# A change to a kernel

A Trainium2 kernel in Tile. Each change is traced through the code before it is run; then its result is given, and at the end why.

## The inputs

From the reference program:

~~~python
D_MODEL = 1024
BATCH = 1
SEQ = 256
DEPTH = 2
PLE_DIM = 256
D_FF = 2752
M_HEADS = 4
M_HEAD_DIM = 256
M_WIDTH = M_HEADS * M_HEAD_DIM
M_CHUNK = 64
CONV_K = 4
A_Q_HEADS = 16
A_KV_HEADS = 4
A_HEAD_DIM = 64
A_GROUP = A_Q_HEADS // A_KV_HEADS
A_WIDTH = A_Q_HEADS * A_HEAD_DIM
A_KV_WIDTH = A_KV_HEADS * A_HEAD_DIM
WINDOW = 128
A_BLOCK = 128
EPS = 1e-6
N_IN = 4 * M_WIDTH + 2 * M_HEADS + A_WIDTH + 2 * A_KV_WIDTH + 2 * D_MODEL
kernel_name = "hybrid_mlstm_swa_macaron_ple"
_drawn_inputs = setup_inputs
def setup_inputs(seed: int = 0) -> dict:
    key = jax.random.key(seed)
    ks = jax.random.split(key, 32)
    def w(k, fan_in, fan_out, scale=1.0):
        return jax.random.normal(k, (DEPTH, fan_in, fan_out), jnp.float32) * (scale * fan_in ** -0.5)
    def gain(k, n):
        return 1.0 + 0.05 * jax.random.normal(k, (DEPTH, n), jnp.float32)
    f_bias = jnp.linspace(3.0, 6.0, M_HEADS, dtype=jnp.float32)[None, :] + 0.1 * jax.random.normal(ks[10], (DEPTH, M_HEADS), jnp.float32)
    return {
        "x": jax.random.normal(ks[0], (BATCH, SEQ, D_MODEL), jnp.float32),
        "p": jax.random.normal(ks[1], (DEPTH, BATCH, SEQ, PLE_DIM), jnp.float32),
        "ffn1_norm": gain(ks[2], D_MODEL),
        "ffn1_w_gate": w(ks[3], D_MODEL, D_FF),
        "ffn1_w_up": w(ks[4], D_MODEL, D_FF),
        "ffn1_w_down": w(ks[5], D_FF, D_MODEL, 0.5),
        "mix_norm": gain(ks[6], D_MODEL),
        "w_in": w(ks[7], D_MODEL, N_IN),
        "m_conv_w": jax.random.normal(ks[8], (DEPTH, CONV_K, 2 * M_WIDTH), jnp.float32) * (CONV_K ** -0.5),
        "m_conv_b": 0.02 * jax.random.normal(ks[9], (DEPTH, 2 * M_WIDTH), jnp.float32),
        "m_igate_b": 0.1 * jax.random.normal(ks[11], (DEPTH, M_HEADS), jnp.float32),
        "m_fgate_b": f_bias,
        "m_out_norm": gain(ks[12], M_WIDTH),
        "a_q_norm": gain(ks[13], A_HEAD_DIM),
        "a_k_norm": gain(ks[14], A_HEAD_DIM),
        "a_sinks": 0.5 * jax.random.normal(ks[15], (DEPTH, A_Q_HEADS), jnp.float32),
        "w_branch_m": w(ks[16], M_WIDTH, D_MODEL),
        "w_branch_a": w(ks[17], A_WIDTH, D_MODEL),
        "w_out": w(ks[18], D_MODEL, D_MODEL, 0.5),
        "ffn2_norm": gain(ks[19], D_MODEL),
        "ffn2_w_gate": w(ks[20], D_MODEL, D_FF),
        "ffn2_w_up": w(ks[21], D_MODEL, D_FF),
        "ffn2_w_down": w(ks[22], D_FF, D_MODEL, 0.5),
        "ple_norm": gain(ks[23], D_MODEL),
        "ple_gate_w": w(ks[24], D_MODEL, D_MODEL),
        "ple_proj_w": w(ks[25], PLE_DIM, D_MODEL, 0.5),
    }
def setup_inputs(seed=0):
    import zlib
    import numpy as np
    out = dict(_drawn_inputs(seed))
    spreads = {}
    factors = {'ffn1_norm': 3.786,
     'mix_norm': 3.174,
     'm_conv_b': 46.192,
     'm_igate_b': 200.0,
     'm_out_norm': 5.676,
     'a_q_norm': 8.0,
     'a_k_norm': 8.0,
     'a_sinks': 56.852,
     'ffn2_norm': 4.157,
     'ple_norm': 37.663}
    for name, (base, spread) in spreads.items():
        noise = np.random.default_rng([zlib.crc32(name.encode()), seed]).standard_normal(out[name].shape)
        drawn = base * np.exp(spread * noise) if base else spread * noise
        out[name] = __import__('jax').numpy.asarray(drawn.astype(out[name].dtype))
    for name, factor in factors.items():
        out[name] = (out[name] * factor).astype(out[name].dtype)
    return out
~~~

## The kernel

This version passes the check below.

~~~python
from contextlib import ExitStack
import concourse.bass as bass
import concourse.tile as tile
from concourse import mybir
from concourse.masks import make_identity
from concourse._compat import with_exitstack
F32 = mybir.dt.float32
F32R = mybir.dt.float32r
BF16 = mybir.dt.bfloat16
AF = mybir.ActivationFunctionType
ALU = mybir.AluOpType
AX = mybir.AxisListType
PSUM = bass.MemoryType.PSUM
P = 128
D = 1024
T = 256
NT = T // P
KT = D // P
DEPTH = 2
F = 2752
NB = 512
HU, QU = 2048, 1024
MH = 4
MD = 256
AQ, AKV, AG, AD = 16, 4, 4, 64
EPS = 1e-6
NEG = -1e30
LATE = 6
VW = MD + 2
SLOT = MH * VW
C_V, C_O, C_IF, C_AQ, C_AKV, C_GM, C_GA = 2048, 3072, 4096, 4104, 5128, 5640, 6664
class Trunk:
    def __init__(self, ctx, tc, a, out):
        self.tc, self.nc, self.a, self.out = tc, tc.nc, a, out
        pool = lambda name, bufs, **k: ctx.enter_context(tc.tile_pool(name=name, bufs=bufs, **k))
        self.const = pool("const", 1)
        self.rawp = pool("raw", 2)
        self.wp = pool("w", 9)
        self.slots = pool("slots", 17)
        self.tmp = pool("tmp", 4)
        self.gp = pool("g", 1)
        self.sc = pool("sc", 5)
        self.small = pool("small", 6)
        self.mmp = pool("mm", 5, space=PSUM)
        self.aux = pool("aux", 3, space=PSUM)
        self.n = 0
        self.jobs, self.bg = [], []
        self.consts()
    def name(self, base):
        self.n += 1
        return f"{base}{self.n}"
    def job(self, load, run, needs=()):
        self.jobs.append((load, run, needs))
    def drive(self):
        ready = self.jobs[0][0]()
        for i, (_, run, needs) in enumerate(self.jobs):
            loaded, ready = ready, None
            for chain in needs:
                self.finish(chain)
            for step, _ in enumerate(run(loaded)):
                if step == 1 and i + 1 < len(self.jobs):
                    ready = self.jobs[i + 1][0]()
                for chain in list(self.bg):
                    self.advance(chain)
            if ready is None and i + 1 < len(self.jobs):
                ready = self.jobs[i + 1][0]()
        for chain in list(self.bg):
            self.finish(chain)
    def advance(self, chain):
        if next(chain[0], self) is self and chain in self.bg:
            self.bg.remove(chain)
    def finish(self, chain):
        while chain in self.bg:
            self.advance(chain)
    def later(self, chain):
        self.bg.append([chain])
        return self.bg[-1]
    def defer(self, fn, *args, steps=1):
        def chain():
            for _ in range(steps):
                yield
            fn(*args)
        return self.later(chain())
    def slot(self, base, dtype=F32):
        return self.slots.tile([P, SLOT], dtype, tag="S", name=self.name(base))
    def temp(self, base, dtype=F32):
        return self.tmp.tile([P, D], dtype, tag="T", name=self.name(base))
    def scr(self, base, dtype=F32):
        return self.sc.tile([P, NB], dtype, tag="sc", name=self.name(base))
    def col(self, base, n=1):
        return self.small.tile([P, n], F32, tag=f"c{n}", name=self.name(base))
    def bank(self, base, dtype=F32):
        return self.mmp.tile([P, NB], dtype, tag="mm", name=self.name(base))
    def abank(self, base, dtype=F32):
        return self.aux.tile([P, NB], dtype, tag="aux", name=self.name(base))
    def consts(self):
        nc, c = self.nc, self.const
        self.ident = c.tile([P, P], F32, name="ident")
        make_identity(nc, self.ident)
        self.identb = c.tile([P, P], BF16, name="identb")
        nc.vector.tensor_copy(self.identb, self.ident)
        self.mhalf = c.tile([P, 32], F32, name="mhalf")
        nc.vector.memset(self.mhalf, -0.5)
        self.h = [c.tile([P, D], F32, name=f"h{t}") for t in range(NT)]
        self.ones = c.tile([MH, P], F32, name="ones")
        nc.vector.memset(self.ones, 1.0)
        def mask(out, base, step, channel):
            nc.gpsimd.memset(out, 0.0)
            nc.gpsimd.affine_select(out=out, in_=out, compare_op=ALU.is_ge, fill=NEG, base=base,
                                    pattern=[[step, P]], channel_multiplier=channel)
        self.mask_st = c.tile([P, P], BF16, name="mask_st")
        mask(self.mask_st, 0, 1, -1)
        self.band = c.tile([P, 2 * P], BF16, name="band")
        mask(self.band[:, :P], -1, 1, -1)
        mask(self.band[:, P:], 0, -1, 1)
    def stream(self, *srcs):
        nc = self.nc
        _, k, n = srcs[0].shape
        raw = self.rawp.tile([P, HU], F32, tag="raw", name=self.name("raw"))
        p0 = 0
        for src in srcs:
            p = src.shape[0]
            nc.sync.dma_start(raw[p0 : p0 + p, : k * n].rearrange("p (k n) -> p k n", k=k), src)
            p0 += p
        run = QU // n
        return [self.parts(raw, i * n, min(run, k - i), n) for i in range(0, k, run)]
    def parts(self, raw, c0, k, n, p=slice(0, P)):
        nc = self.nc
        wh = self.wp.tile([P, QU], F32R, tag="wh", name=self.name("wh"))[:, : k * n]
        wl = self.wp.tile([P, QU], F32R, tag="wl", name=self.name("wl"))[:, : k * n]
        src = raw[p, c0 : c0 + k * n]
        nc.scalar.copy(wh[p], src)
        nc.vector.tensor_tensor(wl[p], src, wh[p].bitcast(F32), op=ALU.subtract)
        return tuple(x.rearrange("p (k n) -> p k n", k=k) for x in (wh, wl))
    def unit(self, w, c0, n=NB):
        src = w[:, c0 : c0 + n].rearrange("(k p) n -> p k n", p=P)
        k = min(KT, HU // n)
        return self.numbered(sum((self.stream(src[:, i : i + k, :]) for i in range(0, KT, k)), []))
    def pair(self, w, c0):
        return [self.unit(w, c0), self.unit(w, c0 + NB)]
    @staticmethod
    def numbered(parts):
        k0, out = 0, []
        for wh, wl in parts:
            out.append((k0, wh, wl))
            k0 += wh.shape[1]
        return out
    def mm3(self, ps, xh, xl, wh, wl, start, stop):
        mm = self.nc.tensor.matmul
        mm(ps, xh, wh, start=start, stop=False)
        mm(ps, xh, wl, start=False, stop=False)
        mm(ps, xl, wh, start=False, stop=stop)
    def project(self, unit, xT, t, base):
        xh, xl = xT
        n = unit[0][1].shape[2]
        ps = self.bank(base)[:, :n]
        tok = slice(t * P, (t + 1) * P)
        for k0, wh, wl in unit:
            for k in range(wh.shape[1]):
                self.mm3(ps, xh(k0 + k, tok), xl(k0 + k, tok), wh[:, k, :], wl[:, k, :],
                         k0 + k == 0, k0 + k == KT - 1)
        return ps
    def projections(self, xT, base, use):
        def run(units):
            for t in range(NT):
                for n, unit in enumerate(units):
                    use(n, t, self.project(unit, xT, t, base))
                    yield
        return run
    def split(self, hi, lo, src):
        self.nc.scalar.copy(hi, src)
        self.nc.vector.tensor_tensor(lo, src, hi.bitcast(F32), op=ALU.subtract)
    def transposes(self, src, n):
        ps = self.abank("tp")
        for j in range(n):
            self.nc.tensor.transpose(ps[:, j * P : (j + 1) * P], src[:, j * P : (j + 1) * P], self.ident)
        return ps[:, : n * P].rearrange("p (j t) -> p j t", j=n)
    def to_T(self, src, xT, k0, t, n=4):
        ps = self.transposes(src, n)
        tok = slice(t * P, (t + 1) * P)
        self.split(xT[0](k0, tok, n), xT[1](k0, tok, n), ps)
    def new_T(self, base, nk=KT):
        def part():
            tiles = [self.slot(base, F32R)[:, : 4 * T].rearrange("p (k t) -> p k t", k=4) for _ in range(0, nk, 4)]
            return lambda k, tok=slice(0, T), n=None, p=slice(0, P): (
                tiles[k // 4][p, k % 4, tok] if n is None else tiles[k // 4][p, k % 4 : k % 4 + n, tok])
        return part(), part()
    def gain(self, vec):
        g = self.gp.tile([P, D], F32, tag="g", name=self.name("g"))
        self.nc.sync.dma_start(g, vec[None, :].to_broadcast([P, D]))
        return g
    def sumsq(self, t, n, ss):
        junk = self.scr("sq")
        self.nc.scalar.activation(junk, self.h[t][:, n * NB : (n + 1) * NB], AF.Square, scale=1.0 / 32.0,
                                  accum_out=ss[:, n : n + 1])
    def power(self, out, x):
        self.nc.gpsimd.tensor_tensor(out, x, self.mhalf[:, : x.shape[-1]], op=ALU.pow)
    def norm(self, t, ss, g, xT):
        nc = self.nc
        ms, r = self.col("ms"), self.col("r")
        nc.vector.scalar_tensor_tensor(ms, ss[:, 0:1], EPS, ss[:, 1:2], op0=ALU.add, op1=ALU.add)
        self.power(r, ms)
        for n in range(2):
            xn = self.scr("xn")
            s = slice(n * NB, (n + 1) * NB)
            nc.vector.scalar_tensor_tensor(xn, self.h[t][:, s], r, g[:, s], op0=ALU.mult, op1=ALU.mult)
            yield_to = self.defer(self.to_T, xn, xT, n * 4, t)
        return yield_to
    def sink(self, scale, following):
        nc, ssq, g = self.nc, {}, []
        def prepare():
            if following is not None:
                g.append(self.gain(following[0]))
        def then(n, t, y):
            hv = self.h[t][:, n * NB : (n + 1) * NB]
            nc.vector.scalar_tensor_tensor(hv, y, scale, hv, op0=ALU.mult, op1=ALU.add)
            if following is None:
                nc.sync.dma_start(self.out[0, t * P : (t + 1) * P, n * NB : (n + 1) * NB], hv)
                return
            if n == 0:
                ssq[t] = self.col("ss", 2)
            self.sumsq(t, n, ssq[t])
            if n == 1:
                self.norm(t, ssq[t], g[0], following[1])
        return prepare, then
    def ffn(self, xT, wg, wu, wd, sink):
        nc = self.nc
        prepare, then = sink
        nk = (F + P - 1) // P
        rest = F - (nk - 1) * P
        low = slice(P - rest, P)
        hT = self.new_T("hid", nk)
        def to_last(hid, k0, t):
            ps = self.abank("tp")
            nc.tensor.transpose(ps[:, :P], hid[:, :P], self.ident)
            nc.tensor.transpose(ps[:, P : 2 * P], hid[:, rest:], self.ident)
            tok = slice(t * P, (t + 1) * P)
            self.split(hT[0](k0, tok), hT[1](k0, tok), ps[:, :P])
            self.split(hT[0](k0 + 1, tok, p=low), hT[1](k0 + 1, tok, p=low), ps[low, P : 2 * P])
        def chunk(c0):
            n = min(NB, F - c0)
            def run(units):
                for t in range(NT):
                    pg = self.project(units[0], xT, t, "pg")
                    sg, hid = self.scr("sg")[:, :n], self.scr("hd")[:, :n]
                    nc.scalar.activation(sg, pg, AF.Silu)
                    yield
                    pu = self.project(units[1], xT, t, "pu")
                    nc.vector.tensor_tensor(hid, sg, pu, op=ALU.mult)
                    if n == NB:
                        self.defer(self.to_T, hid, hT, c0 // P, t)
                    else:
                        self.defer(to_last, hid, c0 // P, t)
                    yield
            self.job(lambda: [self.unit(wg, c0, n), self.unit(wu, c0, n)], run)
        for c0 in range(0, F, NB):
            chunk(c0)
        acc = {}
        def tile_mm(t, n, k, part):
            wh, wl = part
            if k == 0:
                acc[t, n] = self.bank("dn")
            q = slice(0, P) if k < nk - 1 else low
            tok, s = slice(t * P, (t + 1) * P), slice(n * NB, (n + 1) * NB)
            self.mm3(acc[t, n], hT[0](k, tok, p=q), hT[1](k, tok, p=q), wh[q, 0, s], wl[q, 0, s], k == 0, k == nk - 1)
        def rows(k0):
            if k0 + 2 < nk:
                return self.stream(wd[k0 * P : (k0 + 2) * P, :].rearrange("(k p) n -> p k n", p=P))
            raw = self.rawp.tile([P, HU], F32, tag="raw", name=self.name("raw"))
            nc.sync.dma_start(raw[:, :D], wd[k0 * P : (k0 + 1) * P, :])
            nc.sync.dma_start(raw[low, D:], wd[(k0 + 1) * P :, :])
            return [self.parts(raw, 0, 1, D), self.parts(raw, D, 1, D, low)]
        def early(k0):
            def run(parts):
                for i, part in enumerate(parts):
                    for t in range(NT):
                        for n in range(2):
                            tile_mm(t, n, k0 + i, part)
                    yield
            self.job(lambda: rows(k0), run)
        late = nk - LATE
        for k0 in range(0, late, 2):
            early(k0)
        def load():
            prepare()
            return sum((rows(k0) for k0 in range(late, nk, 2)), [])
        def run(parts):
            for t in range(NT):
                for n in range(2):
                    for i, part in enumerate(parts):
                        tile_mm(t, n, late + i, part)
                    then(n, t, acc[t, n])
                    yield
        self.job(load, run)
    def ple(self, l, xT, sink):
        nc, a = self.nc, self.a
        prepare, then = sink
        pT = self.new_T("pT", 2)
        def load():
            prepare()
            for t in range(NT):
                pt = self.scr("p")[:, :256]
                nc.sync.dma_start(pt, a["p"][l, 0, t * P : (t + 1) * P, :])
                self.to_T(pt, pT, 0, t, 2)
            wp = self.stream(a["ple_proj_w"][l].rearrange("(k p) n -> p k n", p=P))
            return wp, self.pair(a["ple_gate_w"][l], 0)
        def run(loaded):
            wp, units = loaded
            for t in range(NT):
                tok = slice(t * P, (t + 1) * P)
                pp = []
                for n in range(2):
                    s = slice(n * NB, (n + 1) * NB)
                    pp.append(self.bank("pp"))
                    for k in range(2):
                        self.mm3(pp[n], pT[0](k, tok), pT[1](k, tok), wp[k][0][:, 0, s], wp[k][1][:, 0, s],
                                 k == 0, k == 1)
                for n in range(2):
                    pg = self.project(units[n], xT, t, "pg")
                    sg = self.scr("sg")
                    nc.scalar.activation(sg, pg, AF.Sigmoid)
                    nc.vector.tensor_tensor(sg, sg, pp[n], op=ALU.mult)
                    then(n, t, sg)
                    yield
        self.job(load, run)
    def mix(self, l, xT, sink):
        nc, a = self.nc, self.a
        w_in = a["w_in"][l]
        prepare, then = sink
        half = lambda n: slice(n * NB, (n + 1) * NB)
        att, rec = Swa(self, l), Mlstm(self, l, xT)
        def first():
            self.per_feature(l)
            return self.pair(w_in, C_AQ)
        self.job(first, self.projections(xT, "q", att.queries))
        def keys(loaded):
            for t in range(NT):
                att.keys(t, self.project(loaded[0], xT, t, "kv"))
                yield
            chain.append(self.later(att.run()))
            rec.log_gates(loaded[1])
            yield
        chain = []
        self.job(lambda: (self.unit(w_in, C_AKV), rec.gate_weights(w_in)), keys)
        self.job(lambda: self.pair(w_in, C_V), self.projections(xT, "v", rec.values))
        ga, og, gm = [], rec.og, []
        def gate(c0, out, gain=None):
            g = []
            def load():
                out.extend(self.slot("gate") for _ in range(NT))
                if gain is not None:
                    g.append(self.gain(gain))
                return self.pair(w_in, c0)
            def use(n, t, ps):
                o = out[t][:, half(n)]
                nc.scalar.activation(o, ps, AF.Sigmoid)
                if g:
                    nc.vector.tensor_tensor(o, o, g[0][:, half(n)], op=ALU.mult)
            self.job(load, self.projections(xT, "gt", use))
        gate(C_GA, ga)
        gate(C_O, og, a["m_out_norm"][l])
        wa = a["w_branch_a"][l].rearrange("(b g j d) n -> g d b j n", b=2, g=2, j=4)
        def load_a():
            return [self.numbered(sum((self.stream(*[wa[g, :, b, :, half(n)] for g in range(2)]) for b in range(2)), []))
                    for n in range(2)]
        def use_a(n, t, ps):
            o = ga[t][:, half(n)]
            nc.vector.tensor_tensor(o, o, ps, op=ALU.mult)
        self.job(load_a, self.projections(att.haT, "ya", use_a), chain)
        for hp in range(MH // 2):
            for part in range(2):
                rec.qk_job(w_in, part, hp)
        gate(C_GM, gm)
        mT = self.new_T("mT")
        def use_m(n, t, ps):
            mg = self.scr("mg")
            nc.vector.tensor_tensor(mg, gm[t][:, half(n)], ps, op=ALU.mult)
            nc.vector.tensor_tensor(mg, mg, ga[t][:, half(n)], op=ALU.add)
            self.defer(self.to_T, mg, mT, n * 4, t)
        self.job(lambda: self.pair(a["w_branch_m"][l], 0), self.projections(rec.hmT, "ym", use_m), rec.chains)
        def load_o():
            prepare()
            return self.pair(a["w_out"][l], 0)
        self.job(load_o, self.projections(mT, "yo", then))
    def per_feature(self, l):
        nc, a = self.nc, self.a
        nc_t = 2 * D // P
        rows = self.scr("rows")[:, :P]
        n = 5 * nc_t
        nc.sync.dma_start(rows[: 4 * nc_t], a["m_conv_w"][l].rearrange("k (c p) -> (k c) p", p=P))
        nc.sync.dma_start(rows[4 * nc_t : n], a["m_conv_b"][l].rearrange("(c p) -> c p", p=P))
        for i, key in enumerate(("a_q_norm", "a_k_norm")):
            for g in range(2):
                nc.sync.dma_start(rows[n + i : n + i + 1, g * AD : (g + 1) * AD], a[key][l][None, :])
        ps = self.abank("tp")
        nc.tensor.transpose(ps[:, : n + 2], rows[: n + 2], self.ident[: n + 2, : n + 2])
        cols = self.small.tile([P, n + 2], F32, tag="feat", bufs=2, name=self.name("feat"))
        nc.vector.tensor_copy(cols, ps[:, : n + 2])
        self.conv_w = lambda k, c: cols[:, k * nc_t + c : k * nc_t + c + 1]
        self.gq, self.gk = cols[:, n : n + 1], cols[:, n + 1 : n + 2]
    def run(self, stages=None):
        nc, a = self.nc, self.a
        plan = []
        for l in range(DEPTH):
            f = lambda i, l=l: (lambda xT, sink: self.ffn(xT, a[f"ffn{i}_w_gate"][l], a[f"ffn{i}_w_up"][l],
                                                     a[f"ffn{i}_w_down"][l], sink))
            plan += [(a["ffn1_norm"][l], f(1), 0.5),
                     (a["mix_norm"][l], lambda xT, sink, l=l: self.mix(l, xT, sink), 1.0),
                     (a["ffn2_norm"][l], f(2), 0.5),
                     (a["ple_norm"][l], lambda xT, sink, l=l: self.ple(l, xT, sink), 1.0)]
        if stages is not None:
            plan = [plan[i] for i in stages]
        xT = self.new_T("uT")
        for t in range(NT):
            nc.sync.dma_start(self.h[t], a["x"][0, t * P : (t + 1) * P, :])
        g = self.gain(plan[0][0])
        for t in range(NT):
            ss = self.col("ss", 2)
            for n in range(2):
                self.sumsq(t, n, ss)
            self.finish(self.norm(t, ss, g, xT))
        for chain in list(self.bg):
            self.finish(chain)
        for i, (_, block, scale) in enumerate(plan):
            following = None
            if i + 1 < len(plan):
                following = (plan[i + 1][0], self.new_T("uT"))
            block(xT, self.sink(scale, following))
            xT = following and following[1]
        self.drive()
class Mlstm:
    def __init__(self, tr, l, xT):
        self.tr, self.nc, self.l, self.xT = tr, tr.nc, l, xT
        self.og, self.v, self.chains = [], {}, []
        self.hmT = tr.new_T("hmT")
        self.q = {}
    def gate_weights(self, w_in):
        tr, nc = self.tr, self.nc
        raw = tr.small.tile([P, KT, 2 * MH], F32, tag="wif", bufs=1, name=tr.name("wif"))
        nc.sync.dma_start(raw, w_in[:, C_IF : C_IF + 2 * MH].rearrange("(k p) n -> p k n", p=P))
        w = [tr.slot("wif", F32R)[:, : KT * P].rearrange("p (k n) -> p k n", k=KT) for _ in range(2)]
        for x in w:
            nc.gpsimd.memset(x.bitcast(F32), 0.0)
        for i in range(2):
            o = (slice(None), slice(None), slice(32 * i, 32 * i + MH))
            tr.split(w[0][o], w[1][o], raw[:, :, i * MH : (i + 1) * MH])
        self.bias = []
        for key in ("m_igate_b", "m_fgate_b"):
            b = tr.small.tile([MH, 1], F32, tag=key, bufs=2, name=tr.name(key))
            nc.sync.dma_start(b, tr.a[key][self.l][:, None])
            self.bias.append(b)
        return w
    def log_gates(self, w):
        tr, nc = self.tr, self.nc
        ps = tr.abank("if")[:, :T]
        for k in range(KT):
            tr.mm3(ps, w[0][:, k, :], w[1][:, k, :], self.xT[0](k), self.xT[1](k), k == 0, k == KT - 1)
        G = [tr.scr("gates")[:MH].rearrange("h (r t) -> h r t", r=2) for _ in range(3)]
        I, LF, Fs, A, M, m = (G[r // 2][:, r % 2, :] for r in range(6))
        e, a0x = A, I[:, :P]
        nM = tr.small.tile([MH, T + P], F32, tag="nM", bufs=1, name=tr.name("nM"))
        nc.vector.tensor_scalar(I, ps[:MH], self.bias[0], None, op0=ALU.add)
        nc.scalar.copy(LF, ps[32 : 32 + MH])
        nc.vector.tensor_scalar(LF, LF, self.bias[1], None, op0=ALU.add)
        nc.vector.scalar_tensor_tensor(e, LF, -1.0, LF, op0=ALU.mult, op1=ALU.max)
        nc.scalar.activation(e, e, AF.Exp, scale=-1.0)
        nc.scalar.activation(e, e, AF.Ln, bias=1.0)
        nc.vector.scalar_tensor_tensor(LF, LF, 0.0, e, op0=ALU.min, op1=ALU.subtract)
        blk = [slice(b * P, (b + 1) * P) for b in range(NT)]
        for b in blk:
            nc.vector.tensor_tensor_scan(Fs[:, b], tr.ones, LF[:, b], 0.0, op0=ALU.mult, op1=ALU.add)
        nc.vector.tensor_tensor(A, I, Fs, op=ALU.subtract)
        nc.vector.tensor_tensor_scan(M[:, blk[0]], tr.ones, A[:, blk[0]], 0.0, op0=ALU.mult, op1=ALU.max)
        nc.vector.tensor_tensor(m[:, blk[0]], Fs[:, blk[0]], M[:, blk[0]], op=ALU.add)
        nc.vector.tensor_tensor_scan(M[:, blk[1]], tr.ones, A[:, blk[1]], m[:, P - 1 : P], op0=ALU.mult, op1=ALU.max)
        nc.vector.tensor_tensor(m[:, blk[1]], Fs[:, blk[1]], M[:, blk[1]], op=ALU.add)
        nc.vector.tensor_scalar(a0x, A[:, blk[0]], Fs[:, P - 1 : P], None, op0=ALU.add)
        nc.vector.tensor_scalar(nM[:, :T], M, -1.0, None, op0=ALU.mult)
        nc.vector.tensor_scalar(nM[:, T:], M[:, blk[1]], -1.0, None, op0=ALU.mult)
        self.nM = nM
        tr.defer(self.gate_columns, (A[:, blk[0]], a0x, A[:, blk[1]], m[:, blk[0]], m[:, blk[1]]), steps=2)
    def gate_columns(self, rows):
        tr, nc = self.tr, self.nc
        pc = tr.abank("tp")[:, : 5 * MH]
        for i, r in enumerate(rows):
            nc.tensor.transpose(pc[:, i * MH : (i + 1) * MH], r, tr.ident[:MH, :MH])
        self.cols = tr.small.tile([P, 5, MH], F32, tag="gcols", bufs=1, name=tr.name("gcols"))
        nc.vector.tensor_copy(self.cols, pc.rearrange("p (i h) -> p i h", i=5))
        self.em = tr.small.tile([P, NT, MH], F32, tag="em", bufs=1, name=tr.name("em"))
        nc.scalar.activation(self.em, self.cols[:, 3:5, :], AF.Exp, scale=-1.0)
    def values(self, n, t, ps):
        tr = self.tr
        if n == 0:
            for part in range(2):
                v = tr.slot("v", F32R).rearrange("p (h n) -> p h n", h=MH)
                self.nc.gpsimd.memset(v[:, :, MD : MD + 1].bitcast(F32), 1.0 - part)
                self.nc.gpsimd.memset(v[:, :, MD + 1 :].bitcast(F32), 0.0)
                self.v[t, part] = v
        s = (slice(None), slice(2 * n, 2 * n + 2), slice(0, MD))
        tr.split(self.v[t, 0][s], self.v[t, 1][s], ps.rearrange("p (h n) -> p h n", h=2))
    def qk_job(self, w_in, part, hp):
        tr, nc, xT = self.tr, self.nc, self.xT
        c0 = part * D + hp * NB
        def run(unit):
            for i in range(2):
                ps = tr.bank("z").rearrange("p (c t) -> p c t", c=2)
                acc = tr.scr("cv").rearrange("p (c t) -> p c t", c=2)
                for c in range(2):
                    cc = slice((2 * i + c) * P, (2 * i + c + 1) * P)
                    for k0, wh, wl in unit:
                        for k in range(wh.shape[1]):
                            kk = k0 + k
                            for w, x in ((wh, 0), (wh, 1), (wl, 0)):
                                nc.tensor.matmul(ps[:, c, :], w[:, k, cc], xT[x](kk), start=kk + c + x == 0 and w is wh,
                                                 stop=kk == KT - 1 and w is wl, skip_group_check=True)
                    f = c0 // P + 2 * i + c
                    w = [tr.conv_w(k, f) for k in range(5)]
                    z, o = ps[:, c, :], acc[:, c, :]
                    nc.scalar.activation(o, z, AF.Identity, bias=w[4], scale=w[3])
                    for s in (1, 2, 3):
                        nc.vector.scalar_tensor_tensor(o[:, s:], z[:, : T - s], w[3 - s], o[:, s:], op0=ALU.mult,
                                                       op1=ALU.add)
                y = tr.scr("cy")
                nc.scalar.activation(y, acc.rearrange("p c t -> p (c t)"), AF.Silu)
                hl = tr.slot("qk", F32R)[:, : 2 * NB].rearrange("p (x n) -> p x n", x=2)
                tr.split(hl[:, 0], hl[:, 1], y)
                hl = [hl[:, x].rearrange("p (c t) -> p c t", c=2) for x in range(2)]
                hd = 2 * hp + i
                if part == 0:
                    self.q[hd] = hl
                else:
                    self.chains.append(tr.later(self.head(hd, self.q[hd], hl)))
                yield
        tr.job(lambda: tr.unit(w_in, c0), run)
    def head(self, hd, q, k):
        tr, nc, cols, v = self.tr, self.nc, self.cols, self.v
        yield
        spans = ((0, slice(0, T), slice(0, T)), (1, slice(P, T), slice(T, T + P)))
        N = T + P
        sp = tr.abank("st")[:, :N]
        first = True
        for s, tt, o in spans:
            ss = slice(s * P, (s + 1) * P)
            for c in range(2):
                for x, y in ((0, 0), (0, 1), (1, 0)):
                    nc.tensor.matmul(sp[:, o], k[x][:, c, ss], q[y][:, c, tt], start=first, stop=c == 1 and x == 1,
                                     skip_group_check=True)
                    first = False
        wp = tr.abank("wt")[:, :N]
        nc.tensor.matmul(wp, tr.ident[:MH, hd : hd + 1].to_broadcast([MH, P]), self.nM, start=True, stop=False,
                         skip_group_check=True)
        for o in (slice(0, P), slice(T, T + P)):
            nc.tensor.matmul(wp[:, o], tr.identb, tr.mask_st, start=False, stop=True, skip_group_check=True)
        w = tr.scr("w")[:, :N]
        for i in range(3):
            o = slice(i * P, (i + 1) * P)
            nc.scalar.activation(w[:, o], wp[:, o], AF.Exp, bias=cols[:, i, hd : hd + 1])
        nc.vector.scalar_tensor_tensor(w, sp, 1.0 / 16.0, w, op0=ALU.mult, op1=ALU.mult)
        pt = tr.temp("mp", F32R)[:, : 2 * N].rearrange("p (x n) -> p x n", x=2)
        tr.split(pt[:, 0], pt[:, 1], w)
        yield
        for t in range(NT):
            ps = tr.abank("num")[:, :VW]
            pairs = [(0, slice(0, P))] if t == 0 else [(0, slice(P, T)), (1, slice(T, N))]
            for i, (s, o) in enumerate(pairs):
                tr.mm3(ps, pt[:, 0, o], pt[:, 1, o], v[s, 0][:, hd, :], v[s, 1][:, hd, :], i == 0, i == len(pairs) - 1)
            den, r, ss, c = tr.col("den"), tr.col("r"), tr.col("ss"), tr.col("c")
            pd = ps[:, MD : MD + 1]
            nc.vector.tensor_tensor(den, pd, self.em[:, t, hd : hd + 1], op=ALU.max)
            nc.vector.scalar_tensor_tensor(den, pd, -1.0, den, op0=ALU.mult, op1=ALU.max)
            nc.vector.reciprocal(r, den)
            nc.vector.tensor_scalar(den, r, 1.0 / 16.0, None, op0=ALU.mult)
            nc.scalar.activation(tr.scr("hm")[:, :MD], ps[:, :MD], AF.Square, scale=den, accum_out=ss)
            nc.vector.tensor_scalar(ss, ss, EPS, None, op0=ALU.add)
            tr.power(c, ss)
            nc.vector.tensor_tensor(c, c, r, op=ALU.mult)
            o = self.og[t][:, hd * MD : (hd + 1) * MD]
            nc.vector.scalar_tensor_tensor(o, ps[:, :MD], c, o, op0=ALU.mult, op1=ALU.mult)
        yield
        for t in range(NT):
            tr.to_T(self.og[t][:, hd * MD : (hd + 1) * MD], self.hmT, 2 * hd, t, 2)
class Swa:
    def __init__(self, tr, l):
        self.tr, self.nc = tr, tr.nc
        self.l = l
        self.haT = self.qT = tr.new_T("qT")
        self.vpad = {}
    def prepare(self):
        tr, nc, a, l = self.tr, self.nc, self.tr.a, self.l
        for s in range(NT):
            v = tr.slot("vpad", F32R)[:, : 2 * NB].rearrange("p (x h d) -> p x h d", x=2, h=AKV)
            nc.gpsimd.memset(v.bitcast(F32), 0.0)
            for part in range(2):
                self.vpad[s, part] = v[:, part]
        self.kT = tr.slot("kT", F32R)[:, : 4 * T].rearrange("p (x b t) -> p x b t", x=2, b=2)
        self.sink = tr.small.tile([P, AQ], F32, tag="sink", bufs=2, name=tr.name("sink"))
        nc.sync.dma_start(self.sink, a["a_sinks"][l][None, :].to_broadcast([P, AQ]))
        self.nsink = tr.small.tile([P, AQ], F32, tag="nsink", bufs=2, name=tr.name("nsink"))
        nc.vector.tensor_scalar(self.nsink, self.sink, -1.0, None, op0=ALU.mult)
    def rms(self, ps, n):
        tr, nc = self.tr, self.nc
        sq, ss, r = tr.scr("sq")[:, : n * AD], tr.col("s8", 8)[:, :n], tr.col("r8", 8)[:, :n]
        nc.scalar.activation(sq, ps, AF.Square, scale=1.0 / 8.0)
        nc.vector.tensor_reduce(ss, sq.rearrange("p (h d) -> p h d", d=AD), axis=AX.X, op=ALU.add)
        nc.vector.tensor_scalar(ss, ss, EPS, None, op0=ALU.add)
        tr.power(r, ss)
        return r
    def put(self, hi, lo, src, gain):
        self.nc.scalar.mul(hi, src, gain)
        self.nc.vector.scalar_tensor_tensor(lo, src, gain, hi.bitcast(F32), op0=ALU.mult, op1=ALU.subtract)
    def keys(self, t, ps):
        tr, nc = self.tr, self.nc
        n = AKV * AD
        r = self.rms(ps[:, :n], AKV)
        kn = tr.scr("kn")[:, :n]
        nc.vector.tensor_tensor(kn.rearrange("p (h d) -> p h d", d=AD), ps[:, :n].rearrange("p (h d) -> p h d", d=AD),
                                r[:, :, None].to_broadcast([P, AKV, AD]), op=ALU.mult)
        for g in range(2):
            v = ps[:, n:].rearrange("p (b g d) -> p b g d", g=2, d=AD)[:, :, g, :]
            o = [self.vpad[t, part].rearrange("p (b g) d -> p b g d", g=2)[:, :, g, g * AD : (g + 1) * AD]
                 for part in range(2)]
            tr.split(o[0], o[1], v)
        tok = slice(t * P, (t + 1) * P)
        tr.defer(lambda: self.put(self.kT[:, 0, :, tok], self.kT[:, 1, :, tok], tr.transposes(kn, 2), tr.gk))
    def queries(self, p, t, ps):
        tr, nc = self.tr, self.nc
        if p + t == 0:
            self.prepare()
        r = self.rms(ps, 8)
        qn = tr.scr("qn")
        for g in range(2):
            nc.vector.tensor_tensor(
                qn.rearrange("p (j g d) -> p g j d", g=2, d=AD)[:, g],
                ps.rearrange("p (g j d) -> p g j d", g=2, d=AD)[:, g],
                r[:, 4 * g : 4 * g + 4, None].to_broadcast([P, 4, AD]), op=ALU.mult)
        tok = slice(t * P, (t + 1) * P)
        tr.defer(lambda: self.put(self.qT[0](4 * p, tok, 4), self.qT[1](4 * p, tok, 4), tr.transposes(qn, 4), tr.gq))
    def run(self):
        groups = [(t, p, g) for t in range(NT) for p in range(2) for g in range(2)]
        n = len(groups)
        pr, ptd, out = {}, {}, {}
        yield
        for i in range(n + 2):
            if i >= 2:
                self.output(*groups[i - 2], ptd.pop(i - 2), out)
            if 1 <= i <= n:
                ptd[i - 1] = self.transposed(*groups[i - 1], pr.pop(i - 1))
            if i < n:
                pr[i] = self.weights(*groups[i])
            yield
    def weights(self, t, p, g):
        tr, nc = self.tr, self.nc
        S = (t + 1) * P
        per = NB // S
        kv = 2 * p + g
        rows = slice(g * AD, (g + 1) * AD)
        tok = slice(t * P, (t + 1) * P)
        hd = slice(4 * kv, 4 * kv + 4)
        pr = tr.temp("pr")[:, : 4 * S].rearrange("p (j s) -> p j s", j=4)
        mx, den, es = tr.col("mx", 4), tr.col("dn", 4), tr.col("es", 4)
        for j0 in range(0, 4, per):
            ps = tr.abank("sc").rearrange("p (j s) -> p j s", j=per)
            mask = tr.band[:, 2 * P - S :]
            nc.tensor.matmul(ps, tr.identb, mask[:, None, :].to_broadcast([P, per, S]), start=True, stop=False,
                             skip_group_check=True)
            for j in range(per):
                for x, y in ((0, 0), (0, 1), (1, 0)):
                    nc.tensor.matmul(ps[:, j, :], self.qT[x](4 * p + j0 + j, tok, p=rows), self.kT[rows, y, p, :S],
                                     start=False, stop=x == 1, skip_group_check=True)
            js = slice(j0, j0 + per)
            nc.vector.tensor_reduce(mx[:, js], ps, axis=AX.X, op=ALU.max)
            nc.vector.scalar_tensor_tensor(mx[:, js], mx[:, js], -0.125, self.nsink[:, hd][:, js], op0=ALU.mult,
                                           op1=ALU.min)
            for j in range(per):
                i = j0 + j
                nc.scalar.activation(pr[:, i, :], ps[:, j, :], AF.Exp, scale=0.125, bias=mx[:, i : i + 1],
                                     accum_out=den[:, i : i + 1])
        nc.vector.tensor_tensor(es, mx, self.sink[:, hd], op=ALU.add)
        nc.scalar.activation(es, es, AF.Exp)
        nc.vector.tensor_tensor(den, den, es, op=ALU.add)
        nc.vector.reciprocal(den, den)
        for j in range(4):
            nc.vector.tensor_scalar(pr[:, j, :], pr[:, j, :], den[:, j : j + 1], None, op0=ALU.mult)
        return pr
    def transposed(self, t, p, g, pr):
        tr, nc = self.tr, self.nc
        ptd = []
        for s in range(t + 1):
            ps = tr.abank("tp")
            for j in range(4):
                nc.tensor.transpose(ps[:, j * P : (j + 1) * P], pr[:, j, s * P : (s + 1) * P], tr.ident)
            ptd.append(tr.temp("ptd", F32R).rearrange("p (x n) -> p x n", x=2))
            tr.split(ptd[s][:, 0], ptd[s][:, 1], ps)
        return ptd
    def output(self, t, p, g, ptd, out):
        tr = self.tr
        if g == 0:
            out[p] = tr.abank("ha")
        for s in range(t + 1):
            tr.mm3(out[p], self.vpad[s, 0][:, 2 * p + g, :], self.vpad[s, 1][:, 2 * p + g, :], ptd[s][:, 0],
                   ptd[s][:, 1], g + s == 0, g == 1 and s == t)
        if g == 1:
            tok = slice(t * P, (t + 1) * P)
            tr.split(self.haT[0](4 * p, tok, 4), self.haT[1](4 * p, tok, 4),
                     out[p].rearrange("p (j t) -> p j t", j=4))
@with_exitstack
def tile_trunk(ctx: ExitStack, tc: tile.TileContext, a, out, stages=None):
    Trunk(ctx, tc, a, out).run(stages)
_INS = ["x", "p", "ffn1_norm", "ffn1_w_gate", "ffn1_w_up", "ffn1_w_down", "mix_norm", "w_in", "m_conv_w", "m_conv_b",
        "m_igate_b", "m_fgate_b", "m_out_norm", "a_q_norm", "a_k_norm", "a_sinks", "w_branch_m", "w_branch_a",
        "w_out", "ffn2_norm", "ffn2_w_gate", "ffn2_w_up", "ffn2_w_down", "ple_norm", "ple_gate_w", "ple_proj_w"]
def kernel(**inputs):
    import numpy as np
    import concourse.bacc as bacc
    from concourse.bass_utils import run_bass_kernel_spmd
    nc = bacc.Bacc("TRN2", target_bir_lowering=False, num_devices=1)
    arrays, args = {}, {}
    for name in _INS:
        arr = np.ascontiguousarray(inputs[name])
        arrays[f"in_{name}_dram"] = arr
        args[name] = nc.dram_tensor(f"in_{name}_dram", arr.shape, mybir.dt.from_np(arr.dtype), kind="ExternalInput").ap()
    out = nc.dram_tensor("out_0_dram", (1, T, D), F32, kind="ExternalOutput").ap()
    with tile.TileContext(nc) as tc:
        tile_trunk(tc, args, out)
    r = run_bass_kernel_spmd(nc, [arrays], core_ids=[0])
    return r.results[0]["out_0_dram"]
~~~

## The check

Each version is built for the chip and then run in the instruction-level simulator with its race detector on. The run must end, and the outputs must be finite and agree with the reference within bounds. A version can fail by a data race, a semaphore race, a deadlock, NaN or inf, wrong values, a read of memory that it has not written, or a refusal by the build. The simulator fills memory that was never written with NaN and refuses most reads of bytes that still belong to an earlier tile. Tile gives a tile its slot at its first write; tiles of one tag take their slots in the order in which the code first writes them, while other ready work may be reordered; a deadlock over slots is found when the kernel is built.

## Change 1, to the kernel above

~~~diff
--- before.py
+++ after.py
@@ -160,6 +160,18 @@
                 self.mm3(ps, xh(k0 + k, tok), xl(k0 + k, tok), wh[:, k, :], wl[:, k, :],
                          k0 + k == 0, k0 + k == KT - 1)
         return ps
+    def project_T(self, unit, xT, i, m, base):
+        ps = self.bank(base)[:, : m * T]
+        mm = self.nc.tensor.matmul
+        for c in range(m):
+            cc, o = slice((i + c) * P, (i + c + 1) * P), ps[:, c * T : (c + 1) * T]
+            for k0, wh, wl in unit:
+                for k in range(wh.shape[1]):
+                    kk = k0 + k
+                    mm(o, wh[:, k, cc], xT[0](kk), start=c + kk == 0, stop=False, skip_group_check=True)
+                    mm(o, wh[:, k, cc], xT[1](kk), start=False, stop=False, skip_group_check=True)
+                    mm(o, wl[:, k, cc], xT[0](kk), start=False, stop=kk == KT - 1, skip_group_check=True)
+        return ps
     def projections(self, xT, base, use):
         def run(units):
             for t in range(NT):
@@ -228,33 +240,54 @@
         prepare, then = sink
         nk = (F + P - 1) // P
         rest = F - (nk - 1) * P
-        low = slice(P - rest, P)
+        low = slice(0, rest)
         hT = self.new_T("hid", nk)
-        def to_last(hid, k0, t):
-            ps = self.abank("tp")
-            nc.tensor.transpose(ps[:, :P], hid[:, :P], self.ident)
-            nc.tensor.transpose(ps[:, P : 2 * P], hid[:, rest:], self.ident)
-            tok = slice(t * P, (t + 1) * P)
-            self.split(hT[0](k0, tok), hT[1](k0, tok), ps[:, :P])
-            self.split(hT[0](k0 + 1, tok, p=low), hT[1](k0 + 1, tok, p=low), ps[low, P : 2 * P])
-        def chunk(c0):
-            n = min(NB, F - c0)
+        def by_token(c0):
             def run(units):
                 for t in range(NT):
                     pg = self.project(units[0], xT, t, "pg")
-                    sg, hid = self.scr("sg")[:, :n], self.scr("hd")[:, :n]
+                    sg, hid = self.scr("sg"), self.scr("hd")
                     nc.scalar.activation(sg, pg, AF.Silu)
                     yield
                     pu = self.project(units[1], xT, t, "pu")
                     nc.vector.tensor_tensor(hid, sg, pu, op=ALU.mult)
-                    if n == NB:
-                        self.defer(self.to_T, hid, hT, c0 // P, t)
-                    else:
-                        self.defer(to_last, hid, c0 // P, t)
+                    self.defer(self.to_T, hid, hT, c0 // P, t)
+                    yield
+            self.job(lambda: [self.unit(wg, c0), self.unit(wu, c0)], run)
+        def swiglu(pg, pu, k, n, p=slice(0, P)):
+            w = n * T
+            sg, hid = self.scr("sg")[p, :w], self.scr("hd")[p, :w]
+            nc.scalar.activation(sg, pg, AF.Silu)
+            nc.vector.tensor_tensor(hid, sg, pu, op=ALU.mult)
+            hid = hid.rearrange("p (k t) -> p k t", k=n)
+            self.split(hT[0](k, n=n, p=p), hT[1](k, n=n, p=p), hid)
+        def by_feature(c0, n):
+            def run(units):
+                for i in range(0, n // P, 2):
+                    m = min(2, n // P - i)
+                    pg = self.project_T(units[0], xT, i, m, "pg")
+                    yield
+                    pu = self.project_T(units[1], xT, i, m, "pu")
+                    swiglu(pg, pu, c0 // P + i, m)
                     yield
             self.job(lambda: [self.unit(wg, c0, n), self.unit(wu, c0, n)], run)
-        for c0 in range(0, F, NB):
-            chunk(c0)
+        def last_features(c0):
+            def load():
+                raw = self.rawp.tile([P, HU], F32, tag="raw", name=self.name("raw"))
+                view = raw[:, : KT * P].rearrange("p (k n) -> p k n", k=KT)
+                for i, w in enumerate((wg, wu)):
+                    nc.sync.dma_start(view[:, :, i * rest : (i + 1) * rest],
+                                      w[:, c0:].rearrange("(k p) n -> p k n", p=P))
+                return self.numbered([self.parts(raw, 0, KT, P)])
+            def run(unit):
+                ps = self.project_T(unit, xT, 0, 1, "pg")
+                swiglu(ps[:rest], ps[rest:], nk - 1, 1, low)
+                yield
+            self.job(load, run)
+        by_token(0)
+        for c0 in range(NB, F - rest, NB):
+            by_feature(c0, min(NB, F - rest - c0))
+        last_features(F - rest)
         acc = {}
         def tile_mm(t, n, k, part):
             wh, wl = part
@@ -296,33 +329,34 @@
         nc, a = self.nc, self.a
         prepare, then = sink
         pT = self.new_T("pT", 2)
-        def load():
-            prepare()
+        pp = []
+        def load_p():
             for t in range(NT):
                 pt = self.scr("p")[:, :256]
                 nc.sync.dma_start(pt, a["p"][l, 0, t * P : (t + 1) * P, :])
                 self.to_T(pt, pT, 0, t, 2)
-            wp = self.stream(a["ple_proj_w"][l].rearrange("(k p) n -> p k n", p=P))
-            return wp, self.pair(a["ple_gate_w"][l], 0)
-        def run(loaded):
-            wp, units = loaded
+            return self.stream(a["ple_proj_w"][l].rearrange("(k p) n -> p k n", p=P))
+        def run_p(w):
             for t in range(NT):
                 tok = slice(t * P, (t + 1) * P)
-                pp = []
+                pp.append(self.slot("pp"))
                 for n in range(2):
                     s = slice(n * NB, (n + 1) * NB)
-                    pp.append(self.bank("pp"))
+                    ps = self.bank("pp")
                     for k in range(2):
-                        self.mm3(pp[n], pT[0](k, tok), pT[1](k, tok), wp[k][0][:, 0, s], wp[k][1][:, 0, s],
-                                 k == 0, k == 1)
-                for n in range(2):
-                    pg = self.project(units[n], xT, t, "pg")
-                    sg = self.scr("sg")
-                    nc.scalar.activation(sg, pg, AF.Sigmoid)
-                    nc.vector.tensor_tensor(sg, sg, pp[n], op=ALU.mult)
-                    then(n, t, sg)
-                    yield
-        self.job(load, run)
+                        self.mm3(ps, pT[0](k, tok), pT[1](k, tok), w[k][0][:, 0, s], w[k][1][:, 0, s], k == 0, k == 1)
+                    nc.scalar.copy(pp[t][:, s], ps)
+                yield
+        self.job(load_p, run_p)
+        def load():
+            prepare()
+            return self.pair(a["ple_gate_w"][l], 0)
+        def use(n, t, ps):
+            sg = self.scr("sg")
+            nc.scalar.activation(sg, ps, AF.Sigmoid)
+            nc.vector.tensor_tensor(sg, sg, pp[t][:, n * NB : (n + 1) * NB], op=ALU.mult)
+            then(n, t, sg)
+        self.job(load, self.projections(xT, "pg", use))
     def mix(self, l, xT, sink):
         nc, a = self.nc, self.a
         w_in = a["w_in"][l]
@@ -353,9 +387,9 @@
                 return self.pair(w_in, c0)
             def use(n, t, ps):
                 o = out[t][:, half(n)]
-                nc.scalar.activation(o, ps, AF.Sigmoid)
+                nc.scalar.activation(o, ps, AF.Tanh, scale=0.5)
                 if g:
-                    nc.vector.tensor_tensor(o, o, g[0][:, half(n)], op=ALU.mult)
+                    nc.vector.scalar_tensor_tensor(o, o, 1.0, g[0][:, half(n)], op0=ALU.add, op1=ALU.mult)
             self.job(load, self.projections(xT, "gt", use))
         gate(C_GA, ga)
         gate(C_O, og, a["m_out_norm"][l])
@@ -365,7 +399,7 @@
                     for n in range(2)]
         def use_a(n, t, ps):
             o = ga[t][:, half(n)]
-            nc.vector.tensor_tensor(o, o, ps, op=ALU.mult)
+            nc.vector.scalar_tensor_tensor(o, o, 1.0, ps, op0=ALU.add, op1=ALU.mult)
         self.job(load_a, self.projections(att.haT, "ya", use_a), chain)
         for hp in range(MH // 2):
             for part in range(2):
@@ -374,7 +408,7 @@
         mT = self.new_T("mT")
         def use_m(n, t, ps):
             mg = self.scr("mg")
-            nc.vector.tensor_tensor(mg, gm[t][:, half(n)], ps, op=ALU.mult)
+            nc.vector.scalar_tensor_tensor(mg, gm[t][:, half(n)], 1.0, ps, op0=ALU.add, op1=ALU.mult)
             nc.vector.tensor_tensor(mg, mg, ga[t][:, half(n)], op=ALU.add)
             self.defer(self.to_T, mg, mT, n * 4, t)
         self.job(lambda: self.pair(a["w_branch_m"][l], 0), self.projections(rec.hmT, "ym", use_m), rec.chains)
@@ -405,7 +439,7 @@
             f = lambda i, l=l: (lambda xT, sink: self.ffn(xT, a[f"ffn{i}_w_gate"][l], a[f"ffn{i}_w_up"][l],
                                                      a[f"ffn{i}_w_down"][l], sink))
             plan += [(a["ffn1_norm"][l], f(1), 0.5),
-                     (a["mix_norm"][l], lambda xT, sink, l=l: self.mix(l, xT, sink), 1.0),
+                     (a["mix_norm"][l], lambda xT, sink, l=l: self.mix(l, xT, sink), 0.5),
                      (a["ffn2_norm"][l], f(2), 0.5),
                      (a["ple_norm"][l], lambda xT, sink, l=l: self.ple(l, xT, sink), 1.0)]
         if stages is not None:
@@ -503,25 +537,18 @@
         c0 = part * D + hp * NB
         def run(unit):
             for i in range(2):
-                ps = tr.bank("z").rearrange("p (c t) -> p c t", c=2)
+                ps = tr.project_T(unit, xT, 2 * i, 2, "z").rearrange("p (c t) -> p c t", c=2)
                 acc = tr.scr("cv").rearrange("p (c t) -> p c t", c=2)
-                for c in range(2):
-                    cc = slice((2 * i + c) * P, (2 * i + c + 1) * P)
-                    for k0, wh, wl in unit:
-                        for k in range(wh.shape[1]):
-                            kk = k0 + k
-                            for w, x in ((wh, 0), (wh, 1), (wl, 0)):
-                                nc.tensor.matmul(ps[:, c, :], w[:, k, cc], xT[x](kk), start=kk + c + x == 0 and w is wh,
-                                                 stop=kk == KT - 1 and w is wl, skip_group_check=True)
-                    f = c0 // P + 2 * i + c
-                    w = [tr.conv_w(k, f) for k in range(5)]
-                    z, o = ps[:, c, :], acc[:, c, :]
-                    nc.scalar.activation(o, z, AF.Identity, bias=w[4], scale=w[3])
-                    for s in (1, 2, 3):
-                        nc.vector.scalar_tensor_tensor(o[:, s:], z[:, : T - s], w[3 - s], o[:, s:], op0=ALU.mult,
-                                                       op1=ALU.add)
-                y = tr.scr("cy")
-                nc.scalar.activation(y, acc.rearrange("p c t -> p (c t)"), AF.Silu)
+                taps = [[tr.conv_w(k, c0 // P + 2 * i + c) for k in range(5)] for c in range(2)]
+                for c, w in enumerate(taps):
+                    nc.scalar.activation(acc[:, c, :], ps[:, c, :], AF.Identity, bias=w[4], scale=w[3])
+                for s in (1, 2, 3):
+                    for c, w in enumerate(taps):
+                        o = acc[:, c, s:]
+                        nc.vector.scalar_tensor_tensor(o, ps[:, c, : T - s], w[3 - s], o, op0=ALU.mult, op1=ALU.add)
+                y, acc = tr.scr("cy"), acc.rearrange("p c t -> p (c t)")
+                nc.scalar.activation(y, acc, AF.Tanh, scale=0.5)
+                nc.vector.scalar_tensor_tensor(y, y, 1.0, acc, op0=ALU.add, op1=ALU.mult)
                 hl = tr.slot("qk", F32R)[:, : 2 * NB].rearrange("p (x n) -> p x n", x=2)
                 tr.split(hl[:, 0], hl[:, 1], y)
                 hl = [hl[:, x].rearrange("p (c t) -> p c t", c=2) for x in range(2)]
@@ -555,7 +582,7 @@
         for i in range(3):
             o = slice(i * P, (i + 1) * P)
             nc.scalar.activation(w[:, o], wp[:, o], AF.Exp, bias=cols[:, i, hd : hd + 1])
-        nc.vector.scalar_tensor_tensor(w, sp, 1.0 / 16.0, w, op0=ALU.mult, op1=ALU.mult)
+        nc.vector.scalar_tensor_tensor(w, sp, 1.0 / 64.0, w, op0=ALU.mult, op1=ALU.mult)
         pt = tr.temp("mp", F32R)[:, : 2 * N].rearrange("p (x n) -> p x n", x=2)
         tr.split(pt[:, 0], pt[:, 1], w)
         yield
@@ -573,7 +600,7 @@
             nc.scalar.activation(tr.scr("hm")[:, :MD], ps[:, :MD], AF.Square, scale=den, accum_out=ss)
             nc.vector.tensor_scalar(ss, ss, EPS, None, op0=ALU.add)
             tr.power(c, ss)
-            nc.vector.tensor_tensor(c, c, r, op=ALU.mult)
+            nc.vector.scalar_tensor_tensor(c, c, 0.5, r, op0=ALU.mult, op1=ALU.mult)
             o = self.og[t][:, hd * MD : (hd + 1) * MD]
             nc.vector.scalar_tensor_tensor(o, ps[:, :MD], c, o, op0=ALU.mult, op1=ALU.mult)
         yield
@@ -720,7 +747,7 @@
         arrays[f"in_{name}_dram"] = arr
         args[name] = nc.dram_tensor(f"in_{name}_dram", arr.shape, mybir.dt.from_np(arr.dtype), kind="ExternalInput").ap()
     out = nc.dram_tensor("out_0_dram", (1, T, D), F32, kind="ExternalOutput").ap()
-    with tile.TileContext(nc) as tc:
+    with tile.TileContext(nc, schedule_with_timeline_sim=True) as tc:
         tile_trunk(tc, args, out)
     r = run_bass_kernel_spmd(nc, [arrays], core_ids=[0])
     return r.results[0]["out_0_dram"]
~~~

### Trace

1. The hunks, in order.
 - `project_T`: new helper; one `mm` bank, `m*256` columns, weights stationary, `xT` moving.
 - `ffn`: `low` becomes `slice(0, rest)`; chunk 0 stays by token, chunks 512 to 2560 go by feature, the last 64 features of gate and up share one 128-column product. Touches tags `sc`, `raw`, `wh`, `wl`, `S`, `mm`, `aux`.
 - `ple`: split into two jobs; `pp` moves from `mm` banks to two `S` slots.
 - Gates: `Sigmoid` becomes `Tanh` of half, with a +1 later in `use`, `use_a` and `use_m`; the mix sink scale becomes 0.5.
 - `qk_job`: uses `project_T`, reorders the taps, uses Tanh for SiLU; the score factor becomes 1/64; `c` gains 0.5.
 - `TileContext(nc, schedule_with_timeline_sim=True)`.

2. `project_T`, accumulation bits. For m=2, c=0 writes columns 0:256 and c=1 writes 256:512, 512 fp32, one bank. `start=c + kk == 0` is true only for the first matmul. Does c=1, which never has start, add to old data? The Trainium skill's PSUM page says that a first matmul clears the written-bits of the whole 2 KiB bank on the quadrants it writes. M is 128, so all four quadrants are cleared, and c=1's first write finds clear bits and overwrites. Later products add. For m=1 only 256 columns are written and only those are read. Closed.

3. Operands of `project_T`. `wh[:, k, cc]` is [128,128] and `xT[0](kk)` is [128,256], both F32R, and the result is features by tokens. kk runs 0 to 7 through `k0 + k` with parts of 2 (n=512) or 8 (n=128). The three products are wh·xh, wh·xl and wl·xh, the same set as `mm3`. In `qk_job`, i=0,1 passes 2i, so columns reach (2+1+1)*128=512. Closed.

4. Feature ranges. F=2752, nk=22, rest=64, F-rest=2688. `by_token(0)` covers 0:512. `range(512, 2688, 512)` gives 512, 1024, 1536, 2048, 2560 with n = 512 four times and then 128. Tile indices are 4, 6, ..., 18, and 20 with m=1. `tiles[k // 4][p, k % 4 : k % 4 + n, tok]`: k%4 is 0 or 2 with n=2, never across a tile; k=20 takes index 0 of tile 5. `last_features(2688)` writes k=21, index 1 of tile 5, partitions 0:64. All 22 are covered.
 For n=128, `unit` gives k=min(8,16)=8 and run=1024//128=8: one part [128,8,128].

5. Does the first by-feature product read `xT` before it is transposed? It reads both token tiles at once. `norm` for t=1 defers `to_T` with one step at the previous block's step 3; that step's advance reaches the yield, and the next job's step 0 calls the function. For ffn the next job is `by_token(0)`, whose first product reads only t=0; t=1's transposes are issued after its first yield. By the second job everything has been issued. The t=0 transposes went out at step 2 of the previous job. Closed by `by_token(0)` standing first.

6. `last_features`. Two DMAs fill `view[:, :, 0:64]` and `view[:, :, 64:128]` of a [128,8,128] view; together all 1024 columns that `parts(raw, 0, KT, P)` reads. Output rows 0:64 are gate and 64:128 are up. `swiglu(ps[:rest], ps[rest:], nk - 1, 1, low)`: Silu goes from PSUM 0:64 to SBUF 0:64; the multiply takes `sg` at SBUF partition 0 and `pu` at PSUM partition 64, output at 0. Is that legal? The Trainium skill's VectorE page has the compiler compare start partitions of SBUF inputs only, and its hang condition needs two SBUF tensor inputs in different quadrants. Here one input is in PSUM, and only one. Start 64 with 64 lanes is quadrant-aligned. No printed rule refuses it; a stricter builder check is the residual doubt.

7. The reader of those 64 rows. `tile_mm` uses `q=low=0:64` for k=21 on hT, wh and wl. `rows(20)` loads `raw[low, D:]` with wd's last 64 rows and `parts(raw, D, 1, D, low)` writes wh/wl partitions 0:64. Row r of `wd[2688:]` meets feature 2688+r at partition r. No unwritten partition is read. Closed.

8. Rings in ffn. `pg`, then `pu`, take two of 5 `mm` banks and both are consumed by `swiglu`; the four `dn` accumulators start only in `early(0)`. `sc` gets `sg` and `hd` per `swiglu`, both freed inside it. `by_feature` with n=128 yields twice, so the next load comes at step 1. `last_features` yields once, and `if ready is None` loads afterwards. At n=512, step 1 starts the next 8 weight parts while i=2 still reads the current 8: 9 slots, as with the former t=1 half. The blocked copies wait only on matmuls whose weights are already loaded, and other ready work may pass them. Closed.

9. `S` slots around ffn2 to ple. hT has 12 tiles, uT 4, pT 2, total 18 against 17. `load_p` writes pT at step 1 of the last ffn job, before uT's transposes. Does uT starve? The late job reads k=16..21 only, tiles 4 and 5; hT tiles 0 to 3, hi and lo, were finished by the early jobs, so 8 are released. Then pp adds 2: in ple xT 4 + pT 2 + pp 2 + following 4 = 12. Closed.

10. ple values. `run_p` appends `pp[t]`, copies both 512-column halves from PSUM by ScalarE, and yields twice; `use` runs in the next job and reads `pp[t][:, n * NB : (n + 1) * NB]`, the same bytes. `load_p` now holds only 2 weight parts. `prepare` runs in the second load, before any `then`, so `g[0]` exists. `then` keeps its (t, n) order, n=0 before n=1. Closed.

11. Factors. 1+tanh(z/2)=2σ(z). `use_a` and `use_m` both give doubled terms; `mg` is doubled, and the sink's 0.5 restores it through the linear `w_out`. `og` is 2σ·gain and `c` carries 0.5. Does anything else read `og` or q/k unscaled? `head` multiplies `og` once by `c`. `y=(tanh(x/2)+1)·x` is 2·SiLU for q and for k, product 4, and 1/16 becomes 1/64; the weight term `wp` does not use q or k. The numerator and the denominator column both come from the same `w`. At very negative x, 1+tanh loses relative but not absolute accuracy, about 1e-7. Closed.

12. Taps. For c=0,1 `acc[:, c, :]` is first written in full by Identity with tap 3 and the bias; s=1,2,3 then add `ps[:, c, : T - s]` by tap 3-s. Interleaving c leaves each sum in order. The name `acc` is rebound after `y` is allocated, and its flat view goes to Tanh and to the product. PSUM gives at most one input to each VectorE instruction. Closed.

13. The scheduling argument. Its body is not printed. It may choose another order, but slots still follow code order per tag and dependencies still generate the waits. Steps 8 and 9 found no circular wait that depends on order.

14. Weighing. No fault was found. The riskiest new access is `ps[rest:]` at partition 64 against `sg` at partition 0; it closes because the two are in different memories and aligned. Next come the unseen scheduler flag and the 17-slot ring. The forecast is a pass.

Verdict before the run: it passes the check (chance of passing: 83 in 100).

### Result

The version passed the check.

## Why change 1 passed

A near version deadlocked:

~~~text
DeadlockException: Deadlock detected!
Tile g1407_7394 (needed by I-7395, InstDMACopy from kernel.py::190) is waiting for a slot of tag 'g' of pool 'g' (bufs=1); all of that tag's slots are held by g1122_5823.
Tile wh1150_5885 (needed by I-5887, InstTensorCopy from kernel.py::132) is waiting for a slot of tag 'wh' of pool 'w' (bufs=9); all of that tag's slots are held by wh1128_5841, wh1130_5845, wh1133_5851, wh1135_5855, wh1138_5861, wh1140_5865, wh1143_5871, wh1145_5875, wh1148_5881.
Tile raw1181_6063 (needed by I-6064, InstDMACopy from kernel.py::123) is waiting for a slot of tag 'raw' of pool 'raw' (bufs=2); all of that tag's slots are held by raw1147_5879, raw1176_6053.
[cut]
~~~

From that version to this one (the hunks that bear on the fault; 3 others are left out):

~~~diff
--- before.py
+++ after.py
@@ -297,31 +330,32 @@
         prepare, then = sink
         pT = self.new_T("pT", 2)
-        def load():
-            prepare()
+        pp = []
+        def load_p():
             for t in range(NT):
                 pt = self.scr("p")[:, :256]
                 nc.sync.dma_start(pt, a["p"][l, 0, t * P : (t + 1) * P, :])
                 self.to_T(pt, pT, 0, t, 2)
-            wp = self.stream(a["ple_proj_w"][l].rearrange("(k p) n -> p k n", p=P))
-            return wp, self.pair(a["ple_gate_w"][l], 0)
-        def run(loaded):
-            wp, units = loaded
+            return self.stream(a["ple_proj_w"][l].rearrange("(k p) n -> p k n", p=P))
+        def run_p(w):
             for t in range(NT):
                 tok = slice(t * P, (t + 1) * P)
-                pp = []
+                pp.append(self.slot("pp"))
                 for n in range(2):
                     s = slice(n * NB, (n + 1) * NB)
-                    pp.append(self.bank("pp"))
+                    ps = self.bank("pp")
                     for k in range(2):
-                        self.mm3(pp[n], pT[0](k, tok), pT[1](k, tok), wp[k][0][:, 0, s], wp[k][1][:, 0, s],
-                                 k == 0, k == 1)
-                for n in range(2):
-                    pg = self.project(units[n], xT, t, "pg")
-                    sg = self.scr("sg")
-                    nc.scalar.activation(sg, pg, AF.Sigmoid)
-                    nc.vector.tensor_tensor(sg, sg, pp[n], op=ALU.mult)
-                    then(n, t, sg)
-                    yield
-        self.job(load, run)
+                        self.mm3(ps, pT[0](k, tok), pT[1](k, tok), w[k][0][:, 0, s], w[k][1][:, 0, s], k == 0, k == 1)
+                    nc.scalar.copy(pp[t][:, s], ps)
+                yield
+        self.job(load_p, run_p)
+        def load():
+            prepare()
+            return self.pair(a["ple_gate_w"][l], 0)
+        def use(n, t, ps):
+            sg = self.scr("sg")
+            nc.scalar.activation(sg, ps, AF.Sigmoid)
+            nc.vector.tensor_tensor(sg, sg, pp[t][:, n * NB : (n + 1) * NB], op=ALU.mult)
+            then(n, t, sg)
+        self.job(load, self.projections(xT, "pg", use))
     def mix(self, l, xT, sink):
         nc, a = self.nc, self.a
@@ -707,8 +733,5 @@
 @with_exitstack
 def tile_trunk(ctx: ExitStack, tc: tile.TileContext, a, out, stages=None):
-    from concourse.engine_type import EngineType
-    k = Trunk(ctx, tc, a, out)
-    with tc.manual_schedule(engines={EngineType.PE}):
-        k.run(stages)
+    Trunk(ctx, tc, a, out).run(stages)
 _INS = ["x", "p", "ffn1_norm", "ffn1_w_gate", "ffn1_w_up", "ffn1_w_down", "mix_norm", "w_in", "m_conv_w", "m_conv_b",
         "m_igate_b", "m_fgate_b", "m_out_norm", "a_q_norm", "a_k_norm", "a_sinks", "w_branch_m", "w_branch_a",
~~~

The weight ring was the place most likely to break. Tag `wh` has 9 slots; `ple` needs 2 parts of `ple_proj_w` and 8 of `ple_gate_w`, 10 in all.

The near version took them in one load. Counting `name()` calls from g1122 gives wh1128 and wh1130 for the projection, then wh1133 to wh1150 for the gate. The message shows wh1150 waiting and the first nine held. wh1128 is read last by the `pp` products of t=1. Those follow t=0's `project(units[1], ...)`, which needs wh1150. `tc.manual_schedule(engines={EngineType.PE})` appears to keep TensorE in code order, so the cycle closes; the message does not print its edges. The waits on raw1181 (the half of raw1147 that feeds wh1150 still unconverted) and g1407 likely follow from it.

The original kernel has the same ten-part load and passes: without that `with`, Tile may issue t=1's `pp` products before the t=0 products that read wh1150.

This version drops the `with` and also splits the job. `run_p` records every reader of the projection, and `drive` loads the gate only at step 1, after both `pp` tiles. wh slots then return without needing gate weights, even in code order (split plus PE order: not run). The deciding rule, slots held until their last reader, comes from the message and Tile's slot rule.

The trace in hindsight. The forecast was right. Step 10 came nearest with "`load_p` now holds only 2 weight parts", and recounts correctly, but did not set 2 + 8 = 10 parts against 9 slots, so the protection of the split went unnamed. Step 8 did count the ring, for `ffn` only: 8 current parts plus 8 next, 9 slots. Step 9's 12 + 4 + 2 = 18 against 17 and 8 released tiles recount.

Step 14 ranked `ps[rest:]` at partition 64 as riskiest; the pass settles that doubt for the builder and simulator, not for a chip. Step 13 rested on an unprinted scheduler argument; the pass settles that this build found no deadlock.

To carry over. When a job loads more parts than its ring has slots, check for each part beyond the slots that the last reader of at least one part still held need not follow work needing that part beyond the slots or a later one. Recheck this wherever an engine's order is fixed to code order.
